# A change to a kernel

A Trainium2 kernel in raw Bass. Each change is traced through the code before it is run; then its result is given, and at the end why.

## The inputs

From the reference program:

~~~python
D_MODEL = 1024
BATCH = 1
SEQ = 256
DEPTH = 4
N_MIXERS = 3
N_LAYERS_A = (DEPTH + 2) // 3
N_LAYERS_B = (DEPTH + 1) // 3
N_LAYERS_C = DEPTH // 3
HEAD_DIM = 64
ROT_DIM = HEAD_DIM // 4
ROPE_THETA = 500000.0
NORM_EPS = 1e-6
NEG_INF = -1e30
Q_BLOCK = 128
DIFF_HEADS = D_MODEL // (2 * HEAD_DIM)
DIFF_QK_WIDTH = DIFF_HEADS * 2 * HEAD_DIM
DIFF_V_DIM = 2 * HEAD_DIM
DIFF_SUBLN_EPS = 1e-5
MOBA_HEADS = D_MODEL // HEAD_DIM
MOBA_BLOCK = 256
MOBA_TOPK = 3
NSA_HEADS = D_MODEL // HEAD_DIM
NSA_GROUPS = NSA_HEADS // 4
NSA_REP = NSA_HEADS // NSA_GROUPS
NSA_Q_BLOCK = 64
CMP_LEN = 32
CMP_STRIDE = 16
CMP_HIDDEN = 4 * HEAD_DIM
SLC_BLOCK = 64
SLC_TOPK = 16
WINDOW = 512
FORCED_SCORE = 1e9
NSA_KV_WIDTH = NSA_GROUPS * HEAD_DIM
NSA_IN_WIDTH = NSA_HEADS * HEAD_DIM + 6 * NSA_KV_WIDTH + 3 * NSA_HEADS
D_FF = 2816
DEPTH_2 = 2
RET_HEADS = D_MODEL // 128
RET_QK_DIM = 64
RET_V_DIM = 128
RET_QK = RET_HEADS * RET_QK_DIM
RET_V = RET_HEADS * RET_V_DIM
CHUNK = 128
N_MOD = 6
def setup_inputs(seed=0):
    out = dict(first_inputs(seed))
    for name, value in second_inputs(seed + 1).items():
        if name != "x":
            out[name + "_2"] = value
    return out
def setup_inputs(seed=0):
    import zlib
    import numpy as np
    out = dict(_drawn_inputs(seed))
    spreads = {}
    factors = {'b_ada_2': 8.0, 'norm1_2': 8.0, 'pool_scale_2': 8.0, 'norm2_2': 8.0, 'final_norm_2': 2.869}
    for name, (base, spread) in spreads.items():
        noise = np.random.default_rng([zlib.crc32(name.encode()), seed]).standard_normal(out[name].shape)
        drawn = base * np.exp(spread * noise) if base else spread * noise
        out[name] = jnp.asarray(drawn.astype(out[name].dtype))
    for name, factor in factors.items():
        out[name] = (out[name] * factor).astype(out[name].dtype)
    return out
~~~

## The kernel

This version passes the check below. Parts that the changes do not touch are left out, as marked.

~~~python
import math
from contextlib import ExitStack
import numpy as np
import concourse.bass as bass
from concourse import mybir
F32 = mybir.dt.float32
F32R = mybir.dt.float32r
BF16 = mybir.dt.bfloat16
ALU = mybir.AluOpType
ACT = mybir.ActivationFunctionType
AX = mybir.AxisListType
P = 128
D = 1024
S = 256
KC = D // P
# ... lines 16 to 26 left out
SCALE = 0.125
# ... lines 28 to 78 left out
NSA_BLOCKS = ((1024, 512), (1536, 512), (2048, 512), (0, 512), (2560, 48), (512, 512))
# ... lines 80 to 89 left out
        self.buf, self.turn, self.src, self.rows, self.free, self.after = i % 4, i // 4 + 1, src, rows, free, after
def build(nc, a, out, mods):
    ctx = ExitStack()
    with ctx:
# ... lines 94 to 102 left out
        def sb(name, shape, dt=F32):
            return take("sb", name, shape, dt)
        def stage_sb(name, shape, dt=F32):
# ... lines 106 to 112 left out
        XH = sb("XH", [P, KC, S], F32R)
        XL = sb("XL", [P, KC, S], F32R)
# ... lines 115 to 118 left out
        G = [sb(f"G{i}", [P, D]) for i in range(4)]
        M = sb("M", [P, 2, D])
        JUNK = sb("JUNK", [P, D], BF16)
        CST = sb("CST", [P, NSMALL])
        ST = sb("ST", [P, 128])
# ... lines 124 to 130 left out
        ps = ctx.enter_context(nc.psum_tensor("ps", [P, 8, 512], F32))
# ... lines 132 to 145 left out
        for st in steps:
# ... lines 147 to 150 left out
        def tile_ffn_in(w, jp, half, st):
            src = w[half * 512:(half + 1) * 512, :].rearrange("(c p) n -> p c n", p=P)
            loads = []
            for ch in ((0, 2), (2, 4)) if not plan else ((0, 4),):
                for gu in range(2):
                    def dst(r, gu=gu, ch=ch):
                        return r[:, :].rearrange("p (c g n) -> p c g n", c=4, g=2)[:, ch[0]:ch[1], gu, :]
# ... lines 158 to 165 stand in the diff
                    between(r0 // 256)
        def tile_cols(w, c0, nw, half, st, kind="w", what=None):
            plan.append(Tile(kind, [(lambda r: r[:, 0:4 * nw].rearrange("p (c n) -> p c n", c=4),
                                     w[half * 512:(half + 1) * 512, c0:c0 + nw].rearrange("(c p) n -> p c n", p=P))],
                             2 * nw, what, st))
        def tiles_proj(w, st):
            for c0, nw in blocks_of(WIDTH[st.kind]):
                tile_cols(w, c0, nw, 0, st)
                tile_cols(w, c0, nw, 1, st)
        def tiles_ffn(w_in, w_out, st):
# ... lines 176 to 184 left out
            tile_rows(w_out, st, lambda r: ada_at({0: (1, 0), 2: (1, 1), 4: (2, 0), 6: (2, 1)}, r))
        for st in steps:
            if st.kind == "ffn":
                tiles_ffn(a["ffn_w_in"][st.i, st.j], a["ffn_w_out"][st.i, st.j], st)
            elif st.kind == "ffn2":
                tiles_ffn(a["w_ffn_in_2"][st.i], a["w_ffn_out_2"][st.i], st)
# ... lines 191 to 197 stand in the diff
                    tile_cols(a["nsa_w_in"][st.j], c0, nw, 1, st)
                tile_rows(a["nsa_w_out"][st.j], st)
            else:
                tiles_proj(a[f"{st.kind}_w_in"][st.j], st)
                tile_rows(a[f"{st.kind}_w_out"][st.j], st)
# ... lines 203 to 213 left out
        def gains_at(n):
# ... lines 215 to 217 left out
            k2 = (n - st.w0) % 4
            return [GC[:, st.k % 2, 2 * k2 + c:2 * k2 + c + 1] for c in range(2)]
        for st in steps:
# ... lines 221 to 224 left out
        s_g = [sem(f"s_g{i}") for i in range(4)]
# ... lines 226 to 232 left out
        s_mixw = sem("s_mixw")
# ... lines 234 to 238 left out
        s_used = sem("s_used")
# ... lines 240 to 255 left out
        s_cp = sem("s_cp")
# ... lines 257 to 264 left out
        s_tn = sem("s_tn")
# ... lines 266 to 269 left out
        s_sc = sem("s_sc")
        s_ma = sem("s_ma")
# ... lines 272 to 280 left out
        s_mix = sem("s_mix")
        s_eq = sem("s_eq")
        s_ev = sem("s_ev")
        s_er = sem("s_er")
        s_ef = sem("s_ef")
        s_o = sem("s_o")
        s_of = sem("s_of")
        s_oh = sem("s_oh")
        s_ol = sem("s_ol")
# ... lines 290 to 315 left out
        s_pb = sem("s_pb")
        s_pl = sem("s_pl")
        s_pg = sem("s_pg")
        s_ph = sem("s_ph")
        s_pll = sem("s_pll")
        s_pe0 = sem("s_pe0")
        s_pd = sem("s_pd")
# ... lines 323 to 392 left out
        for st in steps:
# ... lines 394 to 400 left out
        for st in steps:
# ... lines 402 to 413 left out
                x["QT"] = stage_sb(f"QT{k}", [P, 8, S])
                x["KT"] = stage_sb(f"KT{k}", [P, 8, S])
                x["SB"] = stage_sb(f"SB{k}", [P, 3, 2, 384])
# ... lines 417 to 430 left out
                x["QT"] = stage_sb(f"QT{k}", [P, 8, S])
# ... lines 432 to 452 left out
                x["SB"] = stage_sb(f"SB{k}", [P, 3, 2, 384])
            else:
                x["VV"] = stage_sb(f"VV{k}", [P, 2, D])
                x["GW"] = stage_sb(f"GW{k}", [P, 2, D])
                x["GA"] = stage_sb(f"GA{k}", [P, 2, 2 * D])
                x["PI"] = stage_sb(f"PI{k}", [P, 2, 512])
                x["QT"] = stage_sb(f"QT{k}", [P, 4, S])
                x["KT"] = stage_sb(f"KT{k}", [P, 4, S])
                x["DEC"] = stage_sb(f"DEC{k}", [P, 8, 384])
                x["WG"] = stage_sb(f"WG{k}", [P, 4, P])
                x["PSC"] = stage_sb(f"PSC{k}", [P, 4])
# ... lines 464 to 466 left out
                x["SB"] = stage_sb(f"SB{k}", [P, 3, 2, 384])
                x["PL"] = stage_sb(f"PL{k}", [P, 4, S])
        pair = {"diff": 8, "moba": 8, "nsa": 16, "mix2": 4}
        soft = {"diff": 8, "moba": 8, "nsa": 16}
        signals = {
# ... lines 472 to 475 left out
            "rp": {"diff": 4, "moba": 4, "nsa": 5, "mix2": 2}, "rt": {"diff": 4, "moba": 4, "nsa": 5, "mix2": 2},
            "tb": {"diff": 4, "moba": 4, "nsa": 6, "mix2": 2}, "tn": {"diff": 8, "moba": 8, "nsa": 12, "mix2": 4},
            "mk": {"diff": 1, "moba": 1, "nsa": 1}, "lam": {"diff": 4}, "lex": {"diff": 1}, "sgn": {"diff": 1},
            "mixw": {"diff": 32, "mix2": 48},
            "sc": pair, "ma": {"mix2": 4}, "nm": soft, "ex": soft, "rc": soft,
            "cf": {"diff": 8}, "df": {"diff": 8, "nsa": 16}, "p1": {"nsa": 16}, "d0": {"nsa": 16}, "pf": soft, "pt": soft, "mix": pair,
            "eq": {"diff": 16, "mix2": 16}, "ev": {"diff": 8, "mix2": 4}, "er": {"diff": 8, "mix2": 4},
            "ef": {"diff": 8}, "o": {"diff": 16, "moba": 8, "mix2": 16}, "cg": {"nsa": 16}, "co": {"nsa": 8},
            "of": {"diff": 4, "moba": 4, "mix2": 4}, "oh": {"diff": 4, "moba": 4, "nsa": 8, "mix2": 4},
            "ol": {"diff": 4, "moba": 4, "nsa": 8, "mix2": 4},
            "pb": {"mix2": 4}, "pl": {"mix2": 4}, "pg": {"mix2": 4}, "ph": {"mix2": 4}, "pll": {"mix2": 4},
            "pe0": {"mix2": 2}, "pd": {"mix2": 2}, "gt": {"mix2": 4}, "gm": {"mix2": 4},
            "wf": {"mix2": 4}, "wh": {"mix2": 4}, "wl": {"mix2": 4},
        }
        for st in steps:
            st.c = {name: before(st.k, per) for name, per in signals.items()}
        def bank_of(i):
# ... lines 493 to 507 left out
        def _(e):
            def rows_of_x(t):
                e.dma_start(H[:, t, :], a["x"][0, t * P:(t + 1) * P, :]).then_inc(s_h0[t], 16)
            def windows_of(st, h):
                if h == 0:
                    e.wait_ge(s_used, steps[st.k - 1].w1)
# ... lines 514 to 518 left out
                for t in range(2):
                    r0 = h * 1024 + t * 512
                    e.dma_start(st.t["TM"][:, t, 0:1024].rearrange("p (c n) -> p c n", c=4),
                                w[st.j, 1, r0:r0 + 512, :].rearrange("(c p) n -> p c n", p=P)).then_inc(s_cw, 16)
            rows_of_x(0)
            for t in plan:
# ... lines 525 to 530 left out
                for n, (dst, src) in enumerate(t.loads):
                    first = t.i == 0 and n < 2
                    e.dma_start(dst(RAW[t.buf]), src).then_inc(s_first if first else s_raw[t.buf], 16)
# ... lines 534 to 542 left out
        def _(e):
# ... lines 544 to 546 left out
            def turn(dst, srcs):
# ... lines 548 to 550 left out
            def flip(t, h, b, signal, rows=M):
                turn(ps[:, b, :], [rows[:, t, (4 * h + c) * P:(4 * h + c + 1) * P] for c in range(4)]).then_inc(signal, 1)
# ... lines 553 to 601 left out
            def later_block(st, n, nw, between=None, b=None):
                if b is None:
                    b = 2 * ((n + 1) % 2)
                if n >= 2:
                    e.wait_ge(s_cp, st.c["cp"] + n - 1)
                for k2 in range(4):
                    if between is not None:
                        between(k2)
                    w = st.w0 + 4 * n + k2
                    taken(w)
                    for t in range(2):
                        i = tokens_by(w, k2, t, b, nw, None, None)
                    i.then_inc(s_used, 1)
            def rows_by(w, th, tl, chunks, groups, ready, hook, end0):
                k0 = 0
                for size in groups:
                    for t in range(2):
                        for k in range(k0, k0 + size):
                            if t == 0:
                                taken(w + k)
                            s = (w + k) % NSPLIT
                            ready(k, t)
                            for x, qs in ((th, (HI, LO)), (tl, (HI,))):
                                for q in qs:
                                    for nh in range(2):
                                        i = e.matmul(ps[:, 4 + 2 * t + nh, :], x(k, t), q[s][:, nh * 512:nh * 512 + 512],
                                                     start=(k == 0 and q is HI and x is th),
                                                     stop=(k == chunks - 1 and x is tl))
                            if t == 1:
                                i.then_inc(s_used, 1)
                            elif k == chunks - 1:
                                i.then_inc(end0, 1)
                            hook(k, t)
                    k0 += size
            def no_hook(k, t):
# ... lines 637 to 681 left out
            def scores(st, i, q, k, decay=False, b=None):
                b = 2 * (i % 2) if b is None else b
                for j in range(2):
                    if decay:
                        ops = ((0, 256, k(j, 0, 128), q(j, 0, 256)), (256, 128, k(j, 128, 128), q(j, 128, 128)))
                    else:
                        ops = ((0, 128, q(j, 0, 128), k(j, 0, 128)), (128, 256, q(j, 128, 128), k(j, 0, 256)))
                    masked = not decay
                    for m, (c0, nw, x, y) in enumerate(ops):
                        o = e.matmul(ps[:, b + j, c0:c0 + nw], x, y, start=not (masked and m), stop=not masked,
                                     skip_group_check=masked)
                if masked:
                    IB, MB = st.t["IB"], st.t["MB"]
                    if i == 0:
                        e.wait_ge(s_mk, st.c["mk"] + 1)
                    for j in range(2):
                        for c0 in (0, 256):
                            o = e.matmul(ps[:, b + j, c0:c0 + P], IB[:, :], MB[:, :], start=False, stop=True,
                                         skip_group_check=True)
                o.then_inc(s_sc, 1)
# ... lines 702 to 704 left out
            def probs_turned(st, i, nj):
                SB = st.t["SB"]
# ... lines 707 to 711 left out
            def outputs(st, i, src, u, b, nj, dv, v):
                for j in range(nj):
                    for t in range(2):
                        for kt in range(t + 1):
                            c0 = (0, 128, 256)[t + kt]
                            o = e.matmul(ps[:, b, (t * nj + j) * dv:(t * nj + j + 1) * dv], src[:, u, j, c0:c0 + P],
                                         v(j, kt), start=(kt == 0), stop=(kt == t))
                o.then_inc(s_mix, 1)
            def outputs_by_columns(st, u, b, first, v):
                PT = st.t["PT"]
# ... lines 722 to 727 left out
            def rows_of_outputs(st, w, hook, end0):
                def ready(k, t):
                    if k % 4 == 0:
                        e.wait_ge(s_ol, st.c["ol"] + 2 * (k // 4) + t + 1)
                rows_by(w, lambda k, t: XH[:, k, t * P:(t + 1) * P], lambda k, t: XL[:, k, t * P:(t + 1) * P],
                        8, [4, 4], ready, hook, end0)
            def outputs_flipped(st, half, o):
                e.wait_ge(s_o, st.c["o"] + o)
                for t in range(2):
                    if half == 1:
                        e.wait_ge(s_ol, st.c["ol"] + t + 1)
                    flip(t, half, 2 * t + half, s_of)
            def turns_of_qk(st, n):
                TM = st.t["TM"]
                e.wait_ge(s_rt, st.c["rt"] + n + 1)
                turned_block(st, n, [TM[:, t, n * 512 + c * P:n * 512 + (c + 1) * P] for t in range(2) for c in range(4)])
            def pair_scores(st, i):
                QT, KT = st.t["QT"], st.t["KT"]
                scores(st, i, lambda j, c0, n: QT[64 * j:64 * j + 64, i, c0:c0 + n],
                       lambda j, c0, n: KT[64 * j:64 * j + 64, i, c0:c0 + n], False, bank_of(i))
# ... lines 748 to 755 left out
                def mixed(i):
                    e.wait_ge(s_pt, c["pt"] + i + 1)
                    if i >= 2:
                        e.wait_ge(s_o, c["o"] + (2 * (i - 1) if diff else i - 1))
                    outputs(st, i, st.t["PT"], i % 2, 6 + i % 2, nj, P if diff else 64, value(i))
# ... lines 761 to 795 left out
            def nsa(st):
                c, x = st.c, st.t
                TM, QT, KSW, DT, E, HS, HK, HV, KC, VB, PC, PTC = (x[v] for v in (
# ... lines 799 to 818 left out
                def value(u):
                    c0 = (1792, 2304)[u % 2] + (u // 4) * 64
# ... lines 821 to 870 left out
                def compressed_scores(half):
                    for p in range(4 * half, 4 * half + 4):
                        r0 = 32 * (p % 4)
# ... lines 874 to 909 left out
                def turned(u):
                    SB = x["SB"]
# ... lines 912 to 921 left out
                def mixed(u):
                    p = u // 2
                    e.wait_ge(s_pt, c["pt"] + u + 1)
                    e.wait_ge(s_p1, c["p1"] + u + 1)
                    if u == 0:
                        e.wait_ge(s_tn, c["tn"] + 12)
                    elif u == 2:
                        e.wait_ge(s_cc, 1)
                    elif u % 2 == 0 and p >= 2:
                        e.wait_ge(s_ol, c["ol"] + p - 1)
                    outputs_by_columns(st, u, 6 + p % 2, u % 2 == 0, value(u))
# ... lines 933 to 947 left out
                for u in range(17):
# ... lines 949 to 952 left out
                    if u < 14:
                        if u == 1:
                            e.wait_ge(s_cp, c["cp"] + 5)
# ... lines 956 to 976 left out
                def ready(k, t):
                    if (k, t) == (0, 0):
                        e.wait_ge(s_pt, c["pt"] + 15)
                        e.wait_ge(s_p1, c["p1"] + 15)
                        e.wait_ge(s_ol, c["ol"] + 4)
                    elif (k, t) == (0, 1):
                        e.wait_ge(s_ol, c["ol"] + 8)
                def hook(k, t):
                    if (k, t) == (0, 0):
                        mixed(15)
                        compressed(7)
                    last_hook(st, k, t, 8)
                rows_by(st.w0 + 24, lambda k, t: XH[:, k, t * P:(t + 1) * P], lambda k, t: XL[:, k, t * P:(t + 1) * P],
                        8, [4, 4], ready, hook, s_end0)
# ... lines 991 to 1048 stand in the diff
                    if k % 4 == 0:
                        e.wait_ge(s_wl, c["wl"] + 2 * t + k // 4 + 1)
                def second(k, t):
                    if (k, t) == (1, 0):
# ... lines 1053 to 1076 left out
        def _(e):
# ... lines 1078 to 1080 left out
            def split(upto):
                for n in range(made[0], min(upto, NS)):
                    t, h = split_of[n]
                    if t.i == 0:
                        e.wait_ge(s_raw[t.buf] if h else s_first, 32)
                    elif h == 0:
                        e.wait_ge(s_raw[t.buf], t.landed)
                    if n >= NSPLIT:
                        e.wait_ge(s_used, n - NSPLIT + 1)
                    g = gains_at(n)
                    if g is None:
                        e.activation(HI[n % NSPLIT][:, 0:t.width], RAW[t.buf][:, h * t.width:(h + 1) * t.width],
                                     ACT.Copy).then_inc(s_hi, 1)
# ... lines 1094 to 1102 left out
            def square(src, total, scale, signal):
                u = squares[0] % 2
                squares[0] += 1
                if squared[u] is not None:
                    e.wait_ge(*squared[u])
                signalled[signal.name] += 1
                squared[u] = (signal, signalled[signal.name])
                e.activation(JUNK[:, u * 512:u * 512 + src.shape[1]], src, ACT.Square, scale=scale,
                             accum_out=total).then_inc(signal, 1)
            def high(t, h, b, turned, n, signal):
                e.wait_ge(turned, n)
                e.activation(XH[:, 4 * h:4 * h + 4, t * P:(t + 1) * P], ps[:, b, :].rearrange("p (c n) -> p c n", n=P),
                             ACT.Copy).then_inc(signal, 1)
# ... lines 1116 to 1209 left out
            def turned_out(st, q, X, scale=1.0, b=4):
                e.wait_ge(s_tb, st.c["tb"] + q + 1)
                for t in range(2):
                    e.activation(X[:, :, t * P:(t + 1) * P], ps[:, b + t, :].rearrange("p (c n) -> p c n", n=P), ACT.Copy,
                                 scale=scale).then_inc(s_tn, 1)
# ... lines 1215 to 1217 left out
            def exps(st, i, b=None):
                c, X, NM, SM = st.c, st.t["SB"][:, i % 3], st.t["NM"], st.t["SM"]
# ... lines 1220 to 1234 left out
            def outputs_high(st, half):
                for t in range(2):
                    high(t, half, 2 * t + half, s_of, st.c["of"] + 2 * half + t + 1, s_oh)
# ... lines 1238 to 1241 left out
            def diff_or_moba(st):
                c, TM, QT, KT = st.c, st.t["TM"], st.t["QT"], st.t["KT"]
# ... lines 1244 to 1247 left out
                for n in range(6):
                    if n == 5:
                        split(st.w0 + 27)
                        exps(st, 0, bank_of(0))
                        if diff:
                            LS = st.t["LS"]
# ... lines 1254 to 1259 left out
                    if 1 <= n <= 4:
                        X, scale = (QT, SCALE) if n < 3 else (KT, 1.0)
                        turned_out(st, n - 1, X[:, 4 * ((n - 1) % 2):4 * ((n - 1) % 2) + 4, :], scale)
                def sums(i):
                    e.wait_ge(s_mix, c["mix"] + i + 1)
                    e.wait_ge(s_rc, c["rc"] + i + 1)
                    for t in range(2):
                        square(ps[:, 6 + i % 2, t * P:(t + 1) * P], ST[:, 32 + 6 * i + t:33 + 6 * i + t],
                               st.t["RC"][:, i, t, 0:1], s_eq)
# ... lines 1269 to 1279 left out
            def nsa(st):
                c, x = st.c, st.t
                TM, QT, KSW, XC, GS, HS, HK, HV, KC, PC, PTC, PT = (x[v] for v in (
# ... lines 1283 to 1286 left out
                def block_out(n):
                    c0, nw = NSA_BLOCKS[n]
# ... lines 1289 to 1337 left out
                def scores_copied(half):
                    e.wait_ge(s_cq, half + 1)
                    e.activation(x["CT"][:, half * S:half * S + S], ps[:, 6 + half, 0:S], ACT.Copy).then_inc(s_cr, 1)
# ... lines 1341 to 1353 left out
                def first_head(u):
                    e.wait_ge(s_pf, c["pf"] + u + 1)
                    if u >= 2:
                        e.wait_ge(s_mix, c["mix"] + u - 1)
                    e.activation(PT[:, u % 2, 0, :], ps[:, 2 if u == 15 else 4, 0:384], ACT.Copy).then_inc(s_pt, 1)
                def pair_high(p):
                    e.wait_ge(s_co, c["co"] + p + 1)
                    e.activation(XH[:, p, :], ps[:, 6 + p % 2, 0:S], ACT.Copy).then_inc(s_oh, 1)
# ... lines 1362 to 1382 left out
                split(st.w1 + 2)
            def mix2(st):
                c, x = st.c, st.t
# ... lines 1386 to 1392 stand in the diff
                        dst, func = TQ[:, n], ACT.Copy
                    elif n < 4:
                        dst, func = VV[:, :, (n - 2) * 512:(n - 1) * 512], ACT.Copy
                    elif n < 6:
                        dst, func = GW[:, :, (n - 4) * 512:(n - 3) * 512], ACT.Silu
                    elif n == 6:
                        dst, func = PI[:, :, :], ACT.Copy
                    else:
                        dst, func = GA[:, :, (n - 7) * 512:(n - 6) * 512], ACT.Sigmoid
# ... lines 1402 to 1421 stand in the diff
                split(st.w0 + 62)
                for h in range(2):
                    high(1, h, 2 + h, s_wf, c["wf"] + h + 3, s_wh)
# ... lines 1425 to 1430 left out
        def _(e):
            at = [0, 0]
            def split(upto):
                while at[0] < len(plan):
                    t = plan[at[0]]
                    if t.kind == "w":
# ... lines 1437 to 1441 left out
                        if g is None:
                            e.tensor_tensor(LO[n % NSPLIT][:, 0:w], RAW[t.buf][:, at[1] * w:(at[1] + 1) * w],
                                            HI[n % NSPLIT][:, 0:w].bitcast(F32), ALU.subtract).then_inc(s_lo, 1)
# ... lines 1445 to 1460 left out
            def ada_tile(t):
                q, half = t.what
                A = t.step.t["ACC"][:, q, :]
                if q == 0 and half == 0 and t.step.k > 0:
                    e.wait_ge(s_used, steps[t.step.k - 1].w1)
# ... lines 1466 to 1477 left out
            def low(t, h, b, made, n, signal):
                e.wait_ge(made, n)
                e.tensor_tensor(XL[:, 4 * h:4 * h + 4, t * P:(t + 1) * P], ps[:, b, :].rearrange("p (c n) -> p c n", n=P),
                                XH[:, 4 * h:4 * h + 4, t * P:(t + 1) * P].bitcast(F32), ALU.subtract).then_inc(signal, 1)
# ... lines 1482 to 1512 left out
            def modulated(b):
# ... lines 1514 to 1520 left out
                for t in range(2):
                    n0, n1, v2, r2 = stats_of(k, t)[4:8]
                    def beside(h):
# ... lines 1524 to 1637 left out
            def outputs_low(st, half):
                for t in range(2):
                    low(t, half, 2 * t + half, s_oh, st.c["oh"] + 2 * half + t + 1, s_ol)
# ... lines 1641 to 1649 left out
            def diff(st):
                c, x = st.c, st.t
                TM, SB, SM, RC, CF, LM, LS, SGN = (x[v] for v in ("TM", "SB", "SM", "RC", "CF", "LM", "LS", "SGN"))
# ... lines 1653 to 1669 left out
                def difference(i):
# ... lines 1671 to 1677 left out
                    X = SB[:, i % 3]
# ... lines 1679 to 1682 left out
                def in_place(i):
                    r = ST[:, 36 + 6 * i:38 + 6 * i]
                    e.wait_ge(s_er, c["er"] + i + 1)
                    e.tensor_tensor(r, r, RC[:, i, :, 0], ALU.mult).then_inc(s_ef, 1)
                    e.wait_ge(s_ef, c["ef"] + i + 1)
                    for t in range(2):
                        e.scalar_tensor_tensor(out=M[:, t, i * P:(i + 1) * P], in0=ps[:, 6 + i % 2, t * P:(t + 1) * P],
                                               scalar=r[:, t:t + 1], in1=SGN[:, :], op0=ALU.mult, op1=ALU.mult
                                               ).then_inc(s_o, 1)
# ... lines 1692 to 1707 left out
            def moba(st):
# ... lines 1709 to 1712 left out
                def in_place(i):
                    e.wait_ge(s_rc, c["rc"] + i + 1)
                    e.wait_ge(s_mix, c["mix"] + i + 1)
                    e.tensor_tensor(M[:, :, i * P:(i + 1) * P].rearrange("p t (h d) -> p t h d", d=64),
                                    ps[:, 6 + i % 2, 0:256].rearrange("p (t h d) -> p t h d", t=2, d=64),
                                    RC[:, i].unsqueeze(3).to_broadcast([P, 2, 2, 64]), ALU.mult).then_inc(s_o, 1)
# ... lines 1719 to 1732 left out
            def nsa(st):
                c, x = st.c, st.t
                TM, XC, E, KC, HV, VB, PC, MC, SC, CC, CG, PT, RC, GS, SB = (x[v] for v in (
# ... lines 1736 to 1740 left out
                def rotated(n):
                    c0, w = ((1024, 256), (1536, 256), (2048, 256), (0, 512), (512, 512))[n]
# ... lines 1743 to 1803 left out
                def less_maxima(h):
# ... lines 1805 to 1808 left out
                    e.tensor_tensor(pc, pc, mc.unsqueeze(3).to_broadcast([P, 2, 8, 15]), ALU.subtract).then_inc(s_cm, 1)
                def compressed_weights(h):
                    pc, sc, cc = PC[:, :, 8 * h:8 * h + 8, 0:15], SC[:, :, 8 * h:8 * h + 8], CC[:, :, 8 * h:8 * h + 8]
                    e.wait_ge(s_ce, h + 1)
                    e.tensor_reduce(sc, pc, AX.X, ALU.add).then_inc(s_cm, 1)
                    e.wait_ge(s_cm, 6 * h + 4)
                    e.reciprocal(cc, sc).then_inc(s_cm, 1)
                    e.wait_ge(s_cm, 6 * h + 5)
                    e.tensor_tensor(cc, cc, GS[:, :, 8 * h:8 * h + 8, 0], ALU.mult).then_inc(s_cg2, 1)
                    e.wait_ge(s_cg2, h + 1)
                    e.tensor_tensor(pc, pc, cc.unsqueeze(3).to_broadcast([P, 2, 8, 15]), ALU.mult).then_inc(s_cm, 1)
# ... lines 1820 to 1848 left out
                split(st.w0 + 30)
                pair_low(7)
                split(st.w1 + 2)
            def mix2(st):
# ... lines 1853 to 1870 stand in the diff
                        e.wait_ge(s_pe0, c["pe0"] + 1)
                    else:
# ... lines 1873 to 1900 stand in the diff
                        e.wait_ge(s_pe0, c["pe0"] + 2)
                    else:
                        e.wait_ge(s_used, st.w0 + 56)
                    for h in range(2):
                        m = part(M[:, t, :], h)
                        e.tensor_tensor(m, GA[:, t, h * 512:(h + 1) * 512], ps[:, 4 + 2 * t + h, :], ALU.mult
# ... lines 1907 to 1914 stand in the diff
                    low(0, h, h, s_wh, c["wh"] + h + 1, s_wl)
                gated(1)
                split(st.w0 + 62)
                for h in range(2):
                    low(1, h, 2 + h, s_wh, c["wh"] + h + 3, s_wl)
# ... lines 1920 to 1926 left out
        def _(e):
            e.memset(NH[:, :], -0.5).then_inc(s_const, 1)
            e.memset(ONE[:, :], 1.0).then_inc(s_const, 1)
            def load(g):
# ... lines 1931 to 1934 left out
                e.dma_start(G[g.buf][:, :], g.src).then_inc(s_g[g.buf], 16)
            def columns(b):
                if b.k >= 2:
                    e.wait_ge(s_used, steps[b.k - 1].w0)
# ... lines 1939 to 1981 left out
            def ffn(st):
                ROW = st.t["ROW"]
                load_for(bounds[st.k + 1])
                if st.ada:
# ... lines 1986 to 1989 left out
                    for q, (l, blk) in enumerate(st.ada):
                        e.wait_ge(s_row, st.c["row"] + q + 1)
                        e.dma_start(mods[l:l + 1, blk * 512:(blk + 1) * 512], ROW[32 * q:32 * q + 1, :]).then_inc(s_mods, 16)
            def outputs_roots(st, width, eps, at, pairs):
                for i in range(pairs):
                    ss, v, r = (ST[:, at + 3 * width * i + j * width:at + 3 * width * i + (j + 1) * width] for j in range(3))
                    e.wait_ge(s_eq, st.c["eq"] + width * (i + 1))
                    e.tensor_scalar(v, ss, 1.0 / P, eps, ALU.mult, ALU.add).then_inc(s_ev, 1)
                    e.wait_ge(s_ev, st.c["ev"] + i + 1)
                    e.tensor_tensor(r, v, NH[:, 0:width], ALU.pow).then_inc(s_er, 1)
            def diff(st):
                load_for(bounds[st.k + 1])
                phase(st)
                e.dma_start(st.t["SGN"][:, :], a["diff_subln"][st.j, :].partition_broadcast(P)).then_inc(s_mixw, 16)
                e.dma_start(st.t["LM"][:, :, :].rearrange("p a b -> p (a b)"),
                            a["diff_lambda"][st.j].rearrange("a b -> (a b)").partition_broadcast(P)).then_inc(s_mixw, 16)
# ... lines 2006 to 2008 left out
            def nsa(st):
                TM, DT = st.t["TM"], st.t["DT"]
# ... lines 2011 to 2019 left out
                SB, CG = st.t["SB"], st.t["CG"]
# ... lines 2021 to 2026 left out
            def mix2(st):
                x = st.t
                for g in st.bands:
                    load(g)
                phase(st)
                e.dma_start(x["DEC"][:, :, :].rearrange("p h n -> p (h n)"), a["decay"]).then_inc(s_mixw, 16)
# ... lines 2033 to 2040 stand in the diff
            e.dma_start(CS[:, :], a["c_2"][0, :].rearrange("(k p) -> p k", p=P), allow_slow_non_contiguous=True
                        ).then_inc(s_c, 16)
            for u in range(2):
                e.dma_start(W2D[:, :, u, :], a["nsa_cmp_w2"][0, 0].rearrange("(c p) d -> p c d", p=P)).then_inc(s_nw, 16)
# ... lines 2045 to 2078 left out
~~~

## The check

Each version is built for the chip and then run in the instruction-level simulator with its race detector on. The run must end, and the outputs must be finite and agree with the reference within bounds. A version can fail by a data race, a semaphore race, a deadlock, NaN or inf, wrong values, a read of memory that it has not written, or a refusal by the build. The simulator fills memory that was never written with NaN and refuses most reads of bytes that still belong to an earlier tile.

## Change 1, to the kernel above

~~~diff
--- before.py
+++ after.py
@@ -158,8 +158,8 @@
                     c0 = gu * FF + jp * 256
                     loads.append((dst, src[:, ch[0]:ch[1], c0:c0 + 256]))
             plan.append(Tile("w", loads, HW, None, st))
-        def tile_rows(w, st, between=None):
-            for r0 in range(0, w.shape[0], 256):
+        def tile_rows(w, st, between=None, first=0):
+            for r0 in [(first + r) % w.shape[0] for r in range(0, w.shape[0], 256)]:
                 plan.append(Tile("w", [(lambda r: r[:, :].rearrange("p (c n) -> p c n", c=2),
                                         w[r0:r0 + 256, :].rearrange("(c p) n -> p c n", p=P))], HW, None, st))
                 if between is not None:
@@ -191,7 +191,7 @@
             elif st.kind == "mix2":
                 tiles_proj(a["w_in_2"][st.i], st)
                 for name in ("w_pool_o_2", "w_ret_o_2", "w_out_2"):
-                    tile_rows(a[name][st.i], st)
+                    tile_rows(a[name][st.i], st, None, 512 if name == "w_ret_o_2" else 0)
             elif st.kind == "nsa":
                 for c0, nw in NSA_BLOCKS:
                     tile_cols(a["nsa_w_in"][st.j], c0, nw, 0, st)
@@ -991,58 +991,96 @@
             def mix2(st):
                 c, x = st.c, st.t
                 TQ, QT, KT, VV, PI, PL, WG = (x[v] for v in ("TQ", "QT", "KT", "VV", "PI", "PL", "WG"))
+                def pair_scores(i):
+                    scores(st, i, lambda j, c0, n: QT[64 * j:64 * j + 64, i, c0:c0 + n],
+                           lambda j, c0, n: KT[64 * j:64 * j + 64, i, c0:c0 + n], True, 6 if i else 4)
+                def pair_outputs(i):
+                    e.wait_ge(s_ma, c["ma"] + i + 1)
+                    outputs(st, i, x["SB"], i % 3, 4 + i % 2, 2, P, lambda j, kt: VV[:, kt, (2 * i + j) * P:(2 * i + j + 1) * P])
+                def bands():
+                    e.wait_ge(s_cp, c["cp"] + 7)
+                    e.wait_ge(s_ma, c["ma"] + 4)
+                    for g in range(4):
+                        band = st.bands[g // 2]
+                        if g % 2 == 0:
+                            e.wait_ge(s_g[band.buf], 16 * band.turn)
+                        bd = G[band.buf][:, (g % 2) * 512:(g % 2) * 512 + 512]
+                        c0 = (g % 2) * S
+                        e.matmul(ps[:, 6 + g // 2, c0:c0 + 256], PI[:, 0, g * P:(g + 1) * P], bd[:, 0:256], start=True, stop=False)
+                        e.matmul(ps[:, 6 + g // 2, c0 + 128:c0 + 256], PI[:, 1, g * P:(g + 1) * P], bd[:, 384:512],
+                                 start=False, stop=True).then_inc(s_pb, 1)
+                def by_groups():
+                    e.wait_ge(s_o, c["o"] + 16)
+                    for g in range(4):
+                        if g % 2 == 0:
+                            e.wait_ge(s_pl, c["pl"] + g // 2 + 1)
+                        e.matmul(ps[:, 4 + g // 2, (g % 2) * S:(g % 2) * S + S], WG[:, g, :], PL[:, g],
+                                 start=True, stop=True).then_inc(s_pg, 1)
+                def flips_of_pairs(half, b):
+                    for t in range(2):
+                        flip(t, half, b + t, s_of)
+                def beside_blocks(n):
+                    def between(k2):
+                        if (n, k2) == (4, 1):
+                            e.wait_ge(s_tn, c["tn"] + 4)
+                            e.wait_ge(s_mixw, c["mixw"] + 48)
+                            pair_scores(0)
+                        elif (n, k2) == (4, 3):
+                            pair_scores(1)
+                        elif (n, k2) == (5, 1):
+                            e.wait_ge(s_cp, c["cp"] + 4)
+                            pair_outputs(0)
+                        elif (n, k2) == (5, 2):
+                            e.wait_ge(s_ma, c["ma"] + 2)
+                            pair_scores(2)
+                        elif (n, k2) == (5, 3):
+                            pair_outputs(1)
+                        elif (n, k2) == (6, 1):
+                            e.wait_ge(s_ma, c["ma"] + 3)
+                            pair_scores(3)
+                        elif (n, k2) == (6, 3):
+                            e.wait_ge(s_o, c["o"] + 4)
+                            pair_outputs(2)
+                        elif (n, k2) == (7, 1):
+                            e.wait_ge(s_o, c["o"] + 8)
+                            pair_outputs(3)
+                        elif (n, k2) == (7, 3):
+                            bands()
+                        elif (n, k2) == (8, 2):
+                            by_groups()
+                        elif (n, k2) == (10, 2):
+                            e.wait_ge(s_cp, c["cp"] + 10)
+                            flips_of_pairs(1, 0)
+                    return between if n >= 4 else None
                 for n in range(11):
                     if n == 0:
                         first_block(st, 512)
                     else:
-                        later_block(st, n, 512)
+                        later_block(st, n, 512, beside_blocks(n))
                     if 1 <= n <= 2:
                         e.wait_ge(s_rt, c["rt"] + n)
                         turned_block(st, n - 1, [TQ[:, n - 1, t, q * P:(q + 1) * P] for t in range(2) for q in range(4)])
-                e.wait_ge(s_cp, c["cp"] + 11)
-                e.wait_ge(s_tn, c["tn"] + 4)
-                for g in range(4):
-                    band = st.bands[g // 2]
-                    if g % 2 == 0:
-                        e.wait_ge(s_g[band.buf], 16 * band.turn)
-                    bd = G[band.buf][:, (g % 2) * 512:(g % 2) * 512 + 512]
-                    e.matmul(ps[:, 4 + g, 0:256], PI[:, 0, g * P:(g + 1) * P], bd[:, 0:256], start=True, stop=False)
-                    e.matmul(ps[:, 4 + g, 128:256], PI[:, 1, g * P:(g + 1) * P], bd[:, 384:512],
-                             start=False, stop=True).then_inc(s_pb, 1)
-                e.wait_ge(s_mixw, c["mixw"] + 48)
-                for g in range(4):
-                    e.wait_ge(s_pl, c["pl"] + g + 1)
-                    e.matmul(ps[:, g, 0:256], WG[:, g, :], PL[:, g], start=True, stop=True).then_inc(s_pg, 1)
                 def pooled(k, t):
                     if k == 0 and t == 0:
                         e.wait_ge(s_pll, c["pll"] + 4)
+                def beside_pooled(k, t):
+                    if (k, t) == (1, 0):
+                        e.wait_ge(s_cp, c["cp"] + 11)
+                        flips_of_pairs(0, 2)
                 rows_by(st.w0 + 44, lambda k, t: XH[:, k, t * P:(t + 1) * P], lambda k, t: XL[:, k, t * P:(t + 1) * P],
-                        4, [4], pooled, no_hook, s_pe0)
-                def row(X, i):
-                    return lambda j, c0, n: X[64 * j:64 * j + 64, i, c0:c0 + n]
-                def mixed(i):
-                    e.wait_ge(s_ma, c["ma"] + i + 1)
-                    if i % 2 == 0:
-                        e.wait_ge(s_pd, c["pd"] + i // 2 + 1)
-                    outputs(st, i, x["SB"], i % 3, 4 + i, 2, P, lambda j, kt: VV[:, kt, (2 * i + j) * P:(2 * i + j + 1) * P])
-                for i in range(2):
-                    scores(st, i, row(QT, i), row(KT, i), True)
-                for i in range(4):
-                    if i + 2 < 4:
-                        e.wait_ge(s_ma, c["ma"] + i + 1)
-                        scores(st, i + 2, row(QT, i + 2), row(KT, i + 2), True)
-                    if i >= 1:
-                        mixed(i - 1)
-                mixed(3)
-                outputs_flipped(st, 0, 8)
+                        4, [4], pooled, beside_pooled, s_pe0)
+                def turned_pairs(k, t):
+                    if k == 0:
+                        e.wait_ge(s_pd, c["pd"] + t + 1)
+                    if k % 4 == 0:
+                        e.wait_ge(s_ol, c["ol"] + 2 * (k // 4) + t + 1)
                 def beside(k, t):
-                    if (k, t) == (3, 0):
-                        outputs_flipped(st, 1, 16)
                     if (k, t) == (6, 1):
                         for h in range(2):
                             e.wait_ge(s_gm, c["gm"] + h + 1)
                             flip(0, h, h, s_wf)
-                rows_of_outputs(st, st.w0 + 48, beside, s_pe0)
+                rows_by(st.w0 + 48, lambda k, t: XH[:, (k + 4) % 8, t * P:(t + 1) * P],
+                        lambda k, t: XL[:, (k + 4) % 8, t * P:(t + 1) * P], 8, [4, 4], turned_pairs, beside, s_pe0)
                 def both(k, t):
                     if k == 0 and t == 0:
                         e.wait_ge(s_gt, c["gt"] + 2)
@@ -1386,7 +1424,33 @@
                 TQ, QT, KT, VV, GW, PI, GA, PL, PSC = (x[v] for v in ("TQ", "QT", "KT", "VV", "GW", "PI", "GA", "PL", "PSC"))
                 phase(st)
                 second_rows(st)
+                def sums(i):
+                    e.wait_ge(s_mix, c["mix"] + i + 1)
+                    for q in range(4):
+                        square(ps[:, 4 + i % 2, q * P:(q + 1) * P], ST[:, 32 + 12 * i + q:33 + 12 * i + q], 1.0, s_eq)
                 for n in range(11):
+                    if n == 5:
+                        for i in range(2):
+                            split(st.w0 + 26 + 2 * i)
+                            sums(i)
+                    elif n == 6:
+                        split(st.w0 + 32)
+                        sums(2)
+                    elif n == 7:
+                        split(st.w0 + 34)
+                        sums(3)
+                        split(st.w0 + 36)
+                        for g in range(2):
+                            e.wait_ge(s_pb, c["pb"] + 2 * g + 2)
+                            e.activation(PL[:, 2 * g:2 * g + 2, :].rearrange("p g n -> p (g n)"), ps[:, 6 + g, :], ACT.Copy
+                                         ).then_inc(s_pl, 1)
+                    elif n == 10:
+                        split(st.w0 + 47)
+                        e.wait_ge(s_used, st.w0 + 42)
+                        for g in range(4):
+                            e.wait_ge(s_pg, c["pg"] + 2 * (g // 2) + 2)
+                            e.activation(XH[:, g, :], ps[:, 4 + g // 2, (g % 2) * S:(g % 2) * S + S], ACT.Copy,
+                                         scale=PSC[:, g:g + 1]).then_inc(s_ph, 1)
                     if n >= 1:
                         split(st.w0 + 4 * n + 9)
                     if n < 2:
@@ -1402,20 +1466,12 @@
                     copy_out(st, n, dst, 2 * ((n + 1) % 2), 512, func)
                     if 1 <= n <= 2:
                         turned_out(st, n - 1, (QT, KT)[n - 1][:, :, :])
-                for g in range(4):
-                    e.wait_ge(s_pb, c["pb"] + g + 1)
-                    e.activation(PL[:, g], ps[:, 4 + g, 0:256], ACT.Copy).then_inc(s_pl, 1)
-                for g in range(4):
-                    e.wait_ge(s_pg, c["pg"] + g + 1)
-                    e.activation(XH[:, g, :], ps[:, g, 0:256], ACT.Copy, scale=PSC[:, g:g + 1]).then_inc(s_ph, 1)
                 split(st.w0 + 50)
-                for i in range(4):
-                    e.wait_ge(s_mix, c["mix"] + i + 1)
-                    for q in range(4):
-                        square(ps[:, 4 + i, q * P:(q + 1) * P], ST[:, 32 + 12 * i + q:33 + 12 * i + q], 1.0, s_eq)
-                outputs_high(st, 0)
-                split(st.w0 + 54)
-                outputs_high(st, 1)
+                for t in range(2):
+                    high(t, 1, t, s_of, c["of"] + t + 1, s_oh)
+                e.wait_ge(s_used, st.w0 + 48)
+                for t in range(2):
+                    high(t, 0, 2 + t, s_of, c["of"] + t + 3, s_oh)
                 split(st.w0 + 58)
                 for h in range(2):
                     high(0, h, h, s_wf, c["wf"] + h + 1, s_wh)
@@ -1853,18 +1909,57 @@
                 c, x = st.c, st.t
                 TQ, SB, DEC, PSC, GW, GA = (x[v] for v in ("TQ", "SB", "DEC", "PSC", "GW", "GA"))
                 second_rows(st)
+                def decayed(i):
+                    e.wait_ge(s_sc, c["sc"] + i + 1)
+                    if i == 0:
+                        e.wait_ge(s_mixw, c["mixw"] + 48)
+                    if i == 3:
+                        e.wait_ge(s_mix, c["mix"] + 1)
+                    b = 6 if i else 4
+                    e.tensor_tensor(SB[:, i % 3], ps[:, b:b + 2, 0:384], DEC[:, 2 * i:2 * i + 2, :], ALU.mult
+                                    ).then_inc(s_ma, 1)
+                def in_place(i):
+                    r = ST[:, 40 + 12 * i:44 + 12 * i]
+                    e.wait_ge(s_er, c["er"] + i + 1)
+                    if i % 2 == 0:
+                        e.wait_ge(s_cp, c["cp"] + 5 + i // 2)
+                    for q in range(4):
+                        t, h = q // 2, 2 * i + q % 2
+                        e.scalar_tensor_tensor(out=M[:, t, h * P:(h + 1) * P], in0=ps[:, 4 + i % 2, q * P:(q + 1) * P],
+                                               scalar=r[:, q:q + 1], in1=GW[:, t, h * P:(h + 1) * P],
+                                               op0=ALU.mult, op1=ALU.mult).then_inc(s_o, 1)
                 for n in range(11):
+                    if n == 4:
+                        for i in range(2):
+                            split(st.w0 + 22 + 2 * i)
+                            decayed(i)
+                    elif n == 5:
+                        split(st.w0 + 27)
+                        decayed(2)
+                        in_place(0)
+                    elif n == 6:
+                        split(st.w0 + 30)
+                        in_place(1)
+                        decayed(3)
+                    elif n == 7:
+                        split(st.w0 + 34)
+                        in_place(2)
+                        split(st.w0 + 35)
+                        in_place(3)
+                    elif n == 10:
+                        split(st.w0 + 47)
+                        for g in range(4):
+                            e.wait_ge(s_ph, c["ph"] + 2 * (g // 2) + 2)
+                            e.scalar_tensor_tensor(out=XL[:, g, :], in0=ps[:, 4 + g // 2, (g % 2) * S:(g % 2) * S + S],
+                                                   scalar=PSC[:, g:g + 1], in1=XH[:, g, :].bitcast(F32),
+                                                   op0=ALU.mult, op1=ALU.subtract).then_inc(s_pll, 1)
                     if n >= 1:
                         split(st.w0 + 4 * n + 9)
                     if n < 2:
                         rotate(st, n, TQ[:, n].rearrange("p t (h d) -> p t h d", d=64), 32, cst("c32"), cst("s32"))
-                e.wait_ge(s_mixw, c["mixw"] + 48)
-                for g in range(4):
-                    e.wait_ge(s_ph, c["ph"] + g + 1)
-                    e.scalar_tensor_tensor(out=XL[:, g, :], in0=ps[:, g, 0:256], scalar=PSC[:, g:g + 1],
-                                           in1=XH[:, g, :].bitcast(F32), op0=ALU.mult, op1=ALU.subtract
-                                           ).then_inc(s_pll, 1)
                 split(st.w0 + 50)
+                for t in range(2):
+                    low(t, 1, t, s_oh, c["oh"] + t + 1, s_ol)
                 e.wait_ge(s_cp, c["cp"] + 11)
                 for t in range(2):
                     if t == 0:
@@ -1873,28 +1968,8 @@
                         e.wait_ge(s_used, st.w0 + 48)
                     ga = GA[:, t, D:2 * D].rearrange("p (a b) -> p a b", a=2)
                     e.tensor_tensor(ga, ga, ps[:, 4 + 2 * t:6 + 2 * t, :], ALU.mult).then_inc(s_pd, 1)
-                def decayed(i):
-                    e.wait_ge(s_sc, c["sc"] + i + 1)
-                    if i == 3:
-                        e.wait_ge(s_mix, c["mix"] + 1)
-                    b = 2 * (i % 2)
-                    e.tensor_tensor(SB[:, i % 3], ps[:, b:b + 2, 0:384], DEC[:, 2 * i:2 * i + 2, :], ALU.mult
-                                    ).then_inc(s_ma, 1)
-                def in_place(i):
-                    r = ST[:, 40 + 12 * i:44 + 12 * i]
-                    e.wait_ge(s_er, c["er"] + i + 1)
-                    for q in range(4):
-                        t, h = q // 2, 2 * i + q % 2
-                        e.scalar_tensor_tensor(out=M[:, t, h * P:(h + 1) * P], in0=ps[:, 4 + i, q * P:(q + 1) * P],
-                                               scalar=r[:, q:q + 1], in1=GW[:, t, h * P:(h + 1) * P],
-                                               op0=ALU.mult, op1=ALU.mult).then_inc(s_o, 1)
-                for i in range(4):
-                    decayed(i)
-                for i in range(2):
-                    in_place(i)
-                outputs_low(st, 0)
-                for i in range(2, 4):
-                    in_place(i)
+                for t in range(2):
+                    low(t, 0, 2 + t, s_oh, c["oh"] + t + 3, s_ol)
                 def gated(t):
                     if t == 0:
                         e.wait_ge(s_pd, c["pd"] + 2)
@@ -1907,8 +1982,6 @@
                                         ).then_inc(s_gt, 1)
                         e.wait_ge(s_gt, c["gt"] + 2 * t + h + 1)
                         e.tensor_tensor(m, m, GA[:, t, D + h * 512:D + (h + 1) * 512], ALU.add).then_inc(s_gm, 1)
-                split(st.w0 + 54)
-                outputs_low(st, 1)
                 split(st.w0 + 58)
                 gated(0)
                 for h in range(2):
@@ -2033,8 +2106,8 @@
                 e.dma_start(x["WG"][:, :, :], a["w_pool_grp_2"][st.i].rearrange("g i o -> i g o")).then_inc(s_mixw, 16)
                 e.dma_start(x["PSC"][:, :], a["pool_scale_2"][st.i].rearrange("(g o) -> o g", g=4),
                             allow_slow_non_contiguous=True).then_inc(s_mixw, 16)
+                outputs_roots(st, 4, 1e-6, 32, 4)
                 load_for(bounds[st.k + 1])
-                outputs_roots(st, 4, 1e-6, 32, 4)
             columns(bounds[0])
             e.wait_ge(s_const, 2)
             folded(bounds[0])
~~~

### Trace

1. The hunks in order.
- `tile_rows` gains `first`; `w_ret_o_2` is streamed from row 512.
- TensorE `mix2`: scores, outputs, bands and group matmuls move between blocks 4 to 10, in PSUM banks 4 to 7; flips go to banks 0 to 3; the `rows_by` at `w0 + 48` reads chunk `(k + 4) % 8`.
- ScalarE `mix2`: `sums`, `PL` copies (`s_pl`), pooled `XH` copies (`s_ph`) and `high` move or change form.
- VectorE `mix2`: `decayed`, `in_place`, pooled `XL` and `low` move.
- GpSimd `mix2`: `outputs_roots` moves ahead of `load_for`.
- The `signals` table is in no hunk.

2. Rotated rows. The list `[(first + r) % w.shape[0] ...]` with 1024 rows gives 512, 768, 0, 256. Each tile carries two chunks, so `k = 0..7` meets weight chunks 4,5,6,7,0,1,2,3, and the operand is `XH[:, (k + 4) % 8, ...]`. They agree. The other two names pass 0, the old order.

3. Scores and outputs, banks 4 to 7. Blocks use `2 * ((n + 1) % 2)`, banks 0 to 3, so the halves are disjoint. At (4,1), `s_tn + 4` shows that ScalarE has finished reading banks 4 and 5, and `QT`, `KT` are written. `pair_scores(0)` fills 4 and 5; `pair_scores(1)` fills 6 and 7. At (5,1), `s_cp + 4` covers blocks 2 and 3, which are `VV`, and `s_ma + 1` shows that `decayed(0)` has left banks 4 and 5. Scores 2 wait for `s_ma + 2`, scores 3 for `s_ma + 3`: banks 6 and 7 are free each time. Outputs 2 into bank 4 wait for `s_o + 4`, outputs 3 into bank 5 for `s_o + 8`. Could `sums(0)` still be reading bank 4 then? `in_place(0)` waits for `s_er`, which follows `s_ev` and `s_eq + 4`, so it cannot. `SB[:, 0]` is rewritten by `decayed(3)` only after `s_mix + 1`.

4. Circular waits in one step. VectorE at n=5 runs `decayed(2)` (PE at (5,2)) and then `in_place(0)`, needing `s_cp + 5`; ScalarE copies block 4 before its n=5 work. VectorE at n=6 runs `in_place(1)` after `sums(1)`, whose outputs are issued at (5,3), then `decayed(3)` from (6,1). ScalarE at n=6 waits for `s_mix + 3`, issued at (6,3), which needs only `s_o + 4`. At n=7 it waits for `s_mix + 4`, issued at (7,1), needing `s_o + 8` and `s_ma + 4`, both from VectorE n=6. These waits point backwards. `in_place(2)` reads the second `GW` half and waits for `s_cp + 6`, blocks 0 to 5.

5. Bands. `s_cp + 7` covers `PI` (block 6), and `s_ma + 4` frees banks 6 and 7. Two groups share each bank: columns 0 to 255, then 256 to 511. The second group's start clears the bits of the whole 2 KiB bank, as the Trainium skill's PSUM page states, but the first group has issued its last matmul, so no partial sum is lost. ScalarE waits `s_pb` to `c + 2`, then `c + 4`, so each bank is complete before it is read.

6. The new `PL` copies are two per step:
`for g in range(2): ... e.activation(PL[:, 2 * g:2 * g + 2, :]..., ps[:, 6 + g, :], ACT.Copy).then_inc(s_pl, 1)`.
The removed loop ran `for g in range(4)`, one increment each. The reader is now
`if g % 2 == 0: e.wait_ge(s_pl, c["pl"] + g // 2 + 1)`, so it wants base + 1 and base + 2. In the first `mix2` step the base is 0 and the values are 1 and 2: satisfied.

7. Does the base follow the smaller count? The base comes from `st.c = {name: before(st.k, per) ...}` with `"pl": {"mix2": 4}`, and that table is unchanged. The body of `before` is left out, but its results serve as counts of increments from earlier steps: with `"pb": {"mix2": 4}` the waits start at `c["pb"] + ...` on a semaphore that receives 4 a step. `DEPTH_2 = 2`, and the weights are indexed `a["w_in_2"][st.i]`, so there are two `mix2` steps. For the second, `c["pl"]` is 4, while `s_pl` stands at 2. The waits are for 5 and 6. The second step's two copies can only bring it to 4.

8. Could another instruction raise `s_pl`? Its only visible producer in the changed `mix2` code is the loop of step 6, the old producer having been removed. At (8,2) of the second step TensorE executes `by_groups`, passes `s_o + 16`, and then stands at `s_pl >= 5`. No later `mix2` step follows to supply more. TensorE is in-order at this wait, so block 8's remaining matmuls are never issued; ScalarE's `copy_out` of block 8 waits for them, and VectorE then stops too.

9. The other changed counts against the table: `s_pb` 4, `s_pg` 4, `s_ph` 4, `s_pll` 4, `s_sc` 4, `s_ma` 4, `s_mix` 4, `s_eq` 16, `s_o` 16, `s_of` 2 + 2, `s_oh` and `s_ol` 2 + 2, `s_pd` 2, `s_pe0` one per `rows_by`, 2. All match; only `pl` is short, by two.

10. Pooled operands. At n=10 ScalarE waits for `s_used >= w0 + 42`, so weights `w0 + 40` and `w0 + 41`, chunks 0 to 3, are consumed before `XH[:, 0:4]` is overwritten; `s_ph` carries this to the `XL` write. Banks 4 and 5 hold the group results, and `s_pg` at 2 and 4 covers whole banks. `rows_by` at `w0 + 44` writes banks 4 to 7 after `s_pll + 4`.

11. Flips. At (10,2) they go to banks 0 and 1 after `s_cp + 10`. Are chunks 4 to 7 of `XH` still needed by block 10 when `high(t, 1, ...)` writes them? ScalarE runs `copy_out` of block 10 first, and that output needs all its matmuls, so the writes come after. The half-0 flips use banks 2 and 3 after `s_cp + 11`, and `high(t, 0, ...)` waits for `s_used >= w0 + 48`, the end of the pooled rows. No race shows.

12. Weighing. The first `mix2` step runs through on the printed lines, with no bank or operand fault found. The second cannot get past `s_pl >= c["pl"] + 1`: 5 wanted, 4 the most available, on every schedule. The forecast is a hang: TensorE waits in block 8 of the second `mix2` step, and the other engines come to rest behind it.

Verdict before the run: it deadlocks (chance of passing: 3 in 100).

### Result

The version deadlocked.

~~~text
DeadlockException: Deadlock detected!
simulate(): machine quiescent with 57 timeline(s) still parked — deadlock:
  core 0 I-1369: parked on SemWait { wait: SyncWait { sync_type: semaphore, id: 122, ant_name: Some("s_lo"), wait_mode: sem_ge_imm, wait_value: Some(828), wait_reg: None }, receive_overhead_ns: 0 }
  core 0 I-14941: parked on SemWait { wait: SyncWait { sync_type: semaphore, id: 201, ant_name: Some("s_pl"), wait_mode: sem_ge_imm, wait_value: Some(5), wait_reg: None }, receive_overhead_ns: 29 }
  core 0 I-20928: parked on SemWait { wait: SyncWait { sync_type: semaphore, id: 123, ant_name: Some("s_used"), wait_mode: sem_ge_imm, 
~~~

## Trying a fix

Steps 6 to 8 found this fault. Instruction I-14941 is parked on `s_pl` for at least 5, the second step's `c["pl"] + 1` with base 4; two producers per step allow only 4. The cut message also shows `s_lo` at 828, likely downstream. The `pl` count must be 2.

~~~diff
--- before.py
+++ after.py
@@ -484,5 +484,5 @@
             "of": {"diff": 4, "moba": 4, "mix2": 4}, "oh": {"diff": 4, "moba": 4, "nsa": 8, "mix2": 4},
             "ol": {"diff": 4, "moba": 4, "nsa": 8, "mix2": 4},
-            "pb": {"mix2": 4}, "pl": {"mix2": 4}, "pg": {"mix2": 4}, "ph": {"mix2": 4}, "pll": {"mix2": 4},
+            "pb": {"mix2": 4}, "pl": {"mix2": 2}, "pg": {"mix2": 4}, "ph": {"mix2": 4}, "pll": {"mix2": 4},
             "pe0": {"mix2": 2}, "pd": {"mix2": 2}, "gt": {"mix2": 4}, "gm": {"mix2": 4},
             "wf": {"mix2": 4}, "wh": {"mix2": 4}, "wl": {"mix2": 4},
~~~

With 2 per step, the second `mix2` step starts at base 2 and waits for 3 and 4, which its two `PL` copies supply. The first step keeps base 0, and no other count moves. The remaining risk is a fault that the deadlock hid, in the tail of the second step or in the left-out lines, such as a ring wait around `split`. The other counts agree with their producers, so a pass is likely. Chance of passing: 91 in 100.

The patched version passed the check.

The pass confirms that 2 is the per-step count of `s_pl`; the patched version was not run on a chip. The patch cures the fault: it corrects a base, adds no wait, and gives up no overlap and no part of the change. No other printed count needed mending. In the text before the patch, "`s_lo` at 828" gives the count that the wait wants, not the semaphore's value. No run tested the other hunks alone.

## Why change 1 failed

A base taken from the `signals` table must equal the increments really made before the step. The rule comes from the code, where the waits add to `st.c`. Before the change the loop `for g in range(4)` signalled `s_pl` four times a step, which matched the table.

A chip would be harmed too (not run): the Trainium skill's hang page names unsatisfiable semaphore waits as a cause of hangs.

The trace in hindsight. The forecast of the trace was right, and steps 6 to 8 decided it.

Step 4 is false in saying that `s_mix + 3`, issued at (6,3), "needs only `s_o + 4`". `pair_outputs(2)` also executes `e.wait_ge(s_ma, c["ma"] + i + 1)`, that is base + 3, which `decayed(2)` supplies at VectorE's n = 5. That wait also points backwards, so the finding stands.

Step 7 inferred the body of `before`, which is left out; the deadlock and the pass of the patched version bear it out. Step 8 judged producers from printed lines only. The `outputs_roots` move was listed in step 1 and never traced; the patched version passed with it in place.

To carry over. When a change alters how many increments a semaphore gets per step, as by merging signalling instructions, recount them against any table that computes later steps' wait bases, and work the second step's waits as well as the first's.
